# A change to a kernel

A Trainium2 kernel in raw Bass. Each change is traced through the code before it is run; then its result is given, and at the end why.

## The inputs

From the reference program:

~~~python
D_MODEL = 1024
BATCH = 1
SEQ = 256
DEPTH = 1
N_META = 16
BLOCK = 128
LEAD_PAD = BLOCK - N_META
SB_HEAD_DIM = 64
SB_WIDTH = D_MODEL // 2
SB_HEADS = SB_WIDTH // SB_HEAD_DIM
HG_HEAD_DIM = 128
HG_WIDTH = D_MODEL - SB_WIDTH
HG_HEADS = HG_WIDTH // HG_HEAD_DIM
MIX_WIDTH = SB_WIDTH + HG_WIDTH
IN_SPLITS = [SB_WIDTH, SB_WIDTH, SB_WIDTH, HG_WIDTH, HG_WIDTH, HG_WIDTH, HG_WIDTH]
IN_PROJ_WIDTH = sum(IN_SPLITS)
N_GROUPS = 4
EXPERTS_PER_GROUP = 8
N_EXPERTS = N_GROUPS * EXPERTS_PER_GROUP
TOP_K_IN_GROUP = 2
EXPERT_FF = D_MODEL // 2
MOE_BLOCK = 128
EPS = 1e-6
DEPTH_2 = 2
N_MEM = 256
HEAD_DIM = 64
MAIN_W = 3 * D_MODEL // 4
N_HEADS = MAIN_W // HEAD_DIM
MEM_HEADS = 4
MEM_W = D_MODEL - MAIN_W
MEM_HEAD_DIM = MEM_W // MEM_HEADS
MIX_W = MAIN_W + MEM_W
NSA_KV_HEADS = 1
NSA_KV_W = NSA_KV_HEADS * HEAD_DIM
CMP_LEN = 32
CMP_STRIDE = 16
CMP_HIDDEN = 4 * HEAD_DIM
SLC_BLOCK = 64
SLC_TOPK = 16
WINDOW = 512
NSA_Q_CHUNK = 64
FORCE_SCORE = 1.0e4
MOBA_BLOCK = 256
def setup_inputs(seed=0):
    out = dict(first_inputs(seed))
    for name, value in second_inputs(seed + 1).items():
        if name != "x":
            out[name + "_2"] = value
    return out
def setup_inputs(seed=0):
    import zlib
    import numpy as np
    out = dict(_drawn_inputs(seed))
    spreads = {}
    factors = {'hg_gain': 3.282,
     'g_ffn': 2.777,
     'b_router_group': 7.214,
     'b_router_expert': 6.059,
     'g_final': 2.701,
     'a_cmp_pe_k_2': 8.0,
     'a_cmp_w1_k_2': 3.085,
     'a_cmp_w2_k_2': 3.262,
     'a_cmp_pe_v_2': 6.098,
     'a_w_mem_kv_2': 2.828,
     'b_w_mem_kv_2': 2.88,
     'ffn_conv_b_2': 8.0}
    for name, (base, spread) in spreads.items():
        noise = np.random.default_rng([zlib.crc32(name.encode()), seed]).standard_normal(out[name].shape)
        drawn = base * np.exp(spread * noise) if base else spread * noise
        out[name] = jnp.asarray(drawn.astype(out[name].dtype))
    for name, factor in factors.items():
        out[name] = (out[name] * factor).astype(out[name].dtype)
    return out
~~~

## The kernel

This version passes the check below. Parts that the changes do not touch are left out, as marked.

~~~python
from contextlib import ExitStack
import concourse.bass as bass
import numpy as np
from concourse import mybir
F32 = mybir.dt.float32
BF16 = mybir.dt.bfloat16
U8 = mybir.dt.uint8
I32 = mybir.dt.int32
ALU = mybir.AluOpType
ACT = mybir.ActivationFunctionType
AX = mybir.AxisListType
P = 128
T = 256
TB = T // P
D = 1024
KT = D // P
META = 16
S1 = META + T
UNIT = 4096
RING = 6
HALF = 512
# ... lines 22 to 26 left out
HEADS, HD = 12, 64
PAIRS = HEADS // 2
MEM = 256
# ... lines 30 to 33 left out
CMP_PAD = 16
# ... lines 35 to 39 left out
LAST_PAIRS = (STEPS_F - 3, STEPS_F - 2, STEPS_F - 1)
SUM_ORDER = list(range(2, LAST_PAIRS[0])) + [STEPS_F - 1, STEPS_F - 3, STEPS_F - 2]
SLOT_ORDER = (0, 3, 2, 5, 1, 4)
SLOTS = 32
# ... lines 44 to 56 stand in the diff
LATE = 2
A_CUTS = (0, 512, 960, 1444)
DIST_REV = 384
DIST_FWD = 512
FWD_ZERO = (CMP_PAD - 1) * CMP_STRIDE + CMP_LEN - 1
# ... lines 62 to 70 left out
        half = BUCKETS // 2
# ... lines 72 to 79 left out
def ring_units():
    order = [("w_in", c) for c in (4, 3, 0, 1, 2)] + [("scratch", 0), ("w_in", 5), ("w_in", 6), ("w_out", 0), ("w_out", 1)]
    first = {"moe": len(order)}
    order += [("moe", u) for u in range(len(DUO_UNITS))]
# ... lines 84 to 101 left out
class Jobs:
# ... lines 103 to 112 left out
    def bank(self, name, i=0):
# ... lines 114 to 153 left out
        for what, part in beside(i):
            j.add_part(what, part, emptier(what, part))
    for what, part in last_rows():
# ... lines 157 to 205 left out
def build(nc, x, meta_tokens, lb_logits, g_mix, w_in, sb_gain, hg_gain, w_out, g_ffn, w_router_group,
# ... lines 207 to 214 left out
    with ExitStack() as ctx:
        def sb(name, shape, dt=F32):
            return ctx.enter_context(nc.sbuf_tensor(name, shape, dt))
        def sem(name):
            return ctx.enter_context(nc.semaphore(name))
        bank = [ctx.enter_context(nc.psum_tensor(f"bank{i}", [P, HALF], F32)) for i in range(8)]
        ring = sb("ring", [P, RING, UNIT])
        X = sb("X", [P, TB, D])
        R = sb("R", [P, TB, D])
        wide_rows = sb("wide_rows", [P, KT * S1 + 2 * D])
        XT = wide_rows[:, 0:KT * S1].rearrange("p (k t) -> p k t", t=S1)
        rowvec = wide_rows[:, KT * S1:].rearrange("p (a d) -> p a d", d=D)
        arena_and_mem = sb("arena", [P, ARENA + UNIT // 2])
        arena = arena_and_mem[:, 0:ARENA]
        mem_kv = arena_and_mem[:, ARENA:].rearrange("p (a b c) -> p a b c", b=2, c=MEM)
        km, vm = [mem_kv[:, i] for i in range(2)], [mem_kv[:, 2 + i] for i in range(2)]
        ident = sb("ident", [P, P])
        ones = sb("ones", [P, S1])
# ... lines 233 to 239 stand in the diff
        extra = sb("extra", [P, 1], I32)
        iota_i = sb("iota_i", [P, SLOTS], mybir.dt.int32)
        bias36 = sb("bias36", [P, 36])
        gains = sb("gains", [P, KT])
        w_router = sb("w_router", [P, KT, 36])
        w2 = sb("w2", [P, 2, 2, HD])
        def view(at, n, *dims):
            v = arena[:, at:at + n]
            if len(dims) == 2:
                return v.rearrange("p (a b) -> p a b", b=dims[1])
            if len(dims) == 3:
                return v.rearrange("p (a b c) -> p a b c", b=dims[1], c=dims[2])
            return v
        used = [0]
        def take(n, *dims):
            used[0] += n
            assert used[0] <= ARENA, used
            return view(used[0] - n, n, *dims)
        hgk = take(4 * S1, 4, S1)
        logf = take(4 * S1, 4, S1)
        hgq = take(4 * T, 4, T)
        bcum = take(4 * T, 4, T)
        bmeta = take(64, 4, META)
        fmeta = take(64, 4, META)
        at_lev = used[0]
        lev = [take(4 * T, 4, T) for _ in range(2)]
        at_score = used[0]
        score = take(8 * P, 8, P)
        at_hgi = used[0]
        hgi = take(3 * HALF, 3, HALF)
        at_hgg = used[0]
        hgg = take(2 * HALF, 2, HALF)
        S0 = take(HALF)
        S1t = take(HALF)
        sbk = take(4 * S1, 4, S1)
        km_rows = take(HALF)
# ... lines 276 to 281 stand in the diff
        diagonal = R[:, 0, 0:T].rearrange("p (b t) -> p b t", t=P)
        row_share = R[:, 1, 0:T]
        squares, pool_squares = (lev[1][:, :, :].rearrange("p a b -> p (a b)")[:, i * HALF:(i + 1) * HALF] for i in range(2))
        scratch = ring[:, SCRATCH, :]
        sbq = scratch[:, 0:4 * T].rearrange("p (a b) -> p a b", b=T)
        sbmask = scratch[:, 4 * T:4 * T + 2 * S1].rearrange("p (a b) -> p a b", b=S1)
# ... lines 288 to 290 left out
        mem_slot = [n for n, key in enumerate(units) if key == ("mem", 0)][0] % RING
        mem_rows = ring[:, mem_slot, 0:TB * D].rearrange("p (b d) -> p b d", d=D)
        memT = ring[:, mem_slot, TB * D:TB * D + KT * MEM].rearrange("p (k t) -> p k t", t=MEM)
# ... lines 294 to 296 left out
        dist_sb = arena[0:BUCKETS + 1, at_hgi:at_hgi + DIST_REV + DIST_FWD]
        dist_rel = arena[0:BUCKETS + 1, at_hgi + 900:at_hgi + 900 + HEADS]
        dist_out = arena[0:HEADS, at_hgi + 1000:at_hgi + 1000 + DIST_REV + DIST_FWD]
        used[0] = 0
        btab = take(HEADS * T, HEADS, T)
        cbias = view(ARENA - UNIT // 2 - 2 * HEADS * CMP_PAD, 2 * HEADS * CMP_PAD, 2, HEADS * CMP_PAD)
        hidden_F = take(FFT * T, FFT, T)
        at_sums = used[0]
        w_sums = [take(4 * QUARTER, 4, QUARTER) for _ in range(2)] + [view(HEADS * T, 4 * QUARTER, 4, QUARTER)]
        ab = [take(4 * P) for _ in range(3)]
        used[0] = UNIT
# ... lines 308 to 320 stand in the diff
        at_k = used[0]
        kT = take(6 * T, 6, T)
        at_v = used[0]
        vrow = take(2 * 768, 2, 768)
        logit = [take(2 * T, 2, T) for _ in range(LOGITS)]
        at_pT = used[0]
        pT = [take(4 * P) for _ in range(2)]
        vrow0 = view(at_v, 2 * P, 2, P)
        pcT = view(at_v + 2 * P, 3 * T, 3, T)
        vz = view(at_v + 2 * P + 3 * T, 4 * HD, 4, HD)
        pc = view(at_k + 2 * T, 2 * HEADS * 32, 2, HEADS * 32)
        hidT = view(at_k + 2 * T + 768, 4 * 32, 4, 32)
        kz = view(at_k + 2 * T + 896, 2 * CMP_PAD, 2, CMP_PAD)
        hrow = logit[0][:, 0, :]
        shift2 = view(at_pT, 2 * T, 2, T)
# ... lines 336 to 339 left out
            ab[2].rearrange("p (s t) -> p s t", t=P)]
        by_dist = nc.dram_tensor("by_dist", [HEADS, DIST_REV + DIST_FWD], F32).ap()
        by_token = nc.dram_tensor("by_token", [HEADS, P, T], F32).ap()
# ... lines 343 to 349 stand in the diff
        head_ms, head_root = sem("head_ms"), sem("head_root")
        gated_rows, gated_normed, stick_rows = sem("gated_rows"), sem("gated_normed"), sem("stick_rows")
        squared, squares_read = sem("squared"), sem("squares_read")
# ... lines 353 to 356 left out
        pool_step, pool_chain, iota_done = sem("pool_step"), sem("pool_chain"), sem("iota_done")
        dve_step, act_step = sem("dve_step"), sem("act_step")
# ... lines 359 to 371 left out
        moe = {k: sem(f"moe_{k}") for k in ("picks", "gathered", "taken", "gate_up", "silu", "hidden", "turned",
                                            "turned_copied", "down", "row", "extra_known", "gated", "combined")}
        ov = {k: sem(f"over_{k}") for k in ("picks", "loaded", "gathered", "taken", "up", "silu", "hidden", "turned",
                                            "turned_copied", "down", "row", "gated", "done")}
# ... lines 376 to 378 left out
        for ph in ("ffn0", "ffn1"):
            phase_sems[ph] = {k: sem(f"{ph}_{k}") for k in ("tile", "w_sums", "x_sums", "h_sums", "pair_sums", "kept", "summed", "act", "hidden", "used", "first")}
# ... lines 381 to 391 left out
            sem("at_trans"), sem("at_transcopied"), sem("at_out"), sem("at_outcopied"))
        stored = sem("stored")
        zero_ready = sem("zero_ready")
# ... lines 395 to 401 stand in the diff
        def arrivals(n):
            if units[n] == ("mem", 1) or units[n][0] in ("scratch", "none"):
                return 0
            if units[n][0] == "moe":
                return 16 * (DUOS // 2 if units[n][1] < SPARES else DUOS)
            return 32 if units[n][0][:-1] == "ffn_in" else 16
        def use_count(n):
            return sum(arrivals(m) for m in range(n % RING, n + 1, RING))
        emptied = {"A": emptied_a, "V": emptied_v}
        def to_fill(pe, name, i=0):
# ... lines 412 to 415 left out
            return bank[n % jobs.banks]
        def filled(engine, name, i=0):
            n = jobs.number(name, i)
            engine.wait_ge(job_done, n + 1)
            return bank[n % jobs.banks]
# ... lines 421 to 423 left out
        def wait_weights(pe, key):
            n = w_at[key]
            pe.wait_ge(landed[n % RING], use_count(n))
            return ring[:, n % RING, :]
# ... lines 428 to 434 left out
        def width(u):
            _, kind, _, tb, _ = att[u]
# ... lines 437 to 447 left out
        def score_bank(u, seg):
            layer, kind, _, _, _ = att[u]
# ... lines 450 to 479 left out
        def weights_landed(engine, layer, what, j):
            n = ffn_at(layer, what, j)
            engine.wait_ge(landed[n % RING], use_count(n))
# ... lines 483 to 485 left out
        def _(sp):
# ... lines 487 to 516 left out
            def wait_read(n):
# ... lines 518 to 524 left out
                elif what == "moe":
                    sp.wait_ge(moe["down" if c >= 4 else "gate_up"], 2 * (DUOS - 1 if c < SPARES else DUOS))
                elif what[:-1] == "ffn_in":
                    sp.wait_ge(phase_sems["ffn" + what[-1]]["tile"], 2 * c + 2)
                else:
                    ph = phase_sems["ffn" + what[-1]]
                    if 2 * c + 1 < LAST_PAIRS[0]:
                        sp.wait_ge(ph["used"], 2 * c + 2)
                    else:
                        sp.wait_ge(ph["first"], 7)
            def load(n):
# ... lines 536 to 538 left out
                if n >= RING:
                    wait_read(n - RING)
                if what == "mem":
                    sp.dma_start(mem_rows, mem_2[0].rearrange("(b p) d -> p b d", p=P)).then_inc(landed[n % RING], 16)
                    return
                if what[:-1] == "ffn_in":
                    w = ffn_w_in_2[int(what[-1])].rearrange("(k p) (h n) -> p k h n", p=P, h=2)
                    dst = ring[:, n % RING, :].rearrange("p (k h n) -> p k h n", h=2, n=256)
                    for h in range(2):
                        sp.dma_start(dst[:, :, h, :], w[:, :, h, c * 256:(c + 1) * 256]).then_inc(landed[n % RING], 16)
                    return
                elif what[:-1] == "ffn_out":
                    rows = slice(c * 4 * P, min((c + 1) * 4 * P, D_FF))
# ... lines 552 to 558 stand in the diff
                sp.dma_start(dst, src).then_inc(landed[n % RING], 16)
            experts = {"gate": w_expert_gate, "up": w_expert_up, "down": w_expert_down}
# ... lines 561 to 572 stand in the diff
                load(n)
            for layer in range(2):
                sp.dma_start(pack[0:CONV_ROWS, 1 + layer, :],
                             ffn_conv_w_2[layer].rearrange("k (t p) -> (k t) p", p=P)).then_inc(in_pack1, 16)
# ... lines 577 to 586 left out
                sp.dma_start(bias36[:, at:at + n], bass.AP(tensor=v.tensor, offset=v.offset, ap=[[0, P], [1, n]])).then_inc(in_small, 16)
            for kv, v in enumerate((a_cmp_w2_k_2, a_cmp_w2_v_2)):
                sp.dma_start(w2[:, kv, :, :], kmaj(v[0])).then_inc(in_small, 16)
# ... lines 590 to 639 stand in the diff
                        for u in range(6):
                            dst = ring[:, (base + u) % RING, :].rearrange("p (e m) -> p e m", e=1)
                            sp.dma_start(dst, expert(u, i)).then_inc(ov["loaded"], 16)
                sp.wait_ge(ov["done"], more * DUOS + 1)
                for u in range(SPARES, 6):
                    sp.dma_start(ring[:, (base + u) % RING, :], expert(u, DUOS - 1)).then_inc(ov_back, 16)
# ... lines 646 to 650 left out
            for i, (tb, cut) in enumerate(((0, slice(0, D)), (1, slice(0, HALF)), (1, slice(HALF, D)))):
# ... lines 652 to 655 left out
        def _(pe):
            def transposes(name, i, pairs):
                out_bank = to_fill(pe, name, i)
                for (rows, at, n), src in pairs:
                    last = pe.transpose(out_bank[0:rows, at:at + n], src, ident[0:n, 0:n])
                last.then_inc(job_done, 1)
            def product(dst, pairs):
                for k, (lhsT, rhs) in enumerate(pairs):
                    last = pe.matmul(dst, lhsT, rhs, start=k == 0, stop=k == len(pairs) - 1)
                return last
            def keep_awake(n, at):
                for _ in range(n):
                    pe.matmul(bank[at][:, :], zeros[:, 0:P], zeros[:, :], start=True, stop=True)
# ... lines 669 to 708 left out
            def distances(i):
# ... lines 710 to 713 left out
                pe.matmul(b[0:HEADS, 0:n], dist_rel, dist_sb[:, at:at + n], start=True, stop=True).then_inc(job_done, 1)
            def mem_columns(j):
                if j == 0:
                    pe.wait_ge(landed[mem_slot], use_count(w_at["mem", 0]))
                transposes("memT", j, [((P, r * T + tb * P, P), mem_rows[:, tb, (2 * j + r) * P:(2 * j + r + 1) * P])
                                       for r in range(2) for tb in range(TB)])
            def mem_product(name, part):
# ... lines 721 to 725 left out
                if part < 2:
                    pairs = [(w[:, k, m * P:(m + 1) * P], memT[:, k, :]) for k in range(KT)]
                else:
                    pairs = [(memT[:, k, m * P:(m + 1) * P], w[:, k, MEM:2 * MEM]) for k in range(KT)]
                product(b[:, 0:MEM], pairs).then_inc(job_done, 1)
            def w_in_unit(c):
                return wait_weights(pe, ("w_in", c)).rearrange("p (k n) -> p k n", n=HALF)
            def cols_job(name, i, c, wide):
                w = w_in_unit(c)
                b = to_fill(pe, name, i)
                for r in range(1 if wide else 2):
                    m, n, src = (i, S1, slice(0, S1)) if wide else (2 * i + r, T, slice(META, S1))
# ... lines 738 to 833 left out
            def sb_transpose(i):
                tb, h, w, half = sb_unit(i)
                pe.wait_ge(w_ready, i + 1)
                src = beta[i % 3]
# ... lines 838 to 927 left out
            for what, part in last_rows():
                keep_awake({("x2T0", 0): 10, ("mT1", 0): 7, ("x2T1", 0): 13, ("router", 1): 4}.get((what, part), 0), 7)
                other(what, part)
            def rows_from(name, keys, lhs):
                for tb in range(TB):
                    for n, key in enumerate(keys):
# ... lines 934 to 936 left out
            keep_awake(18, 7)
# ... lines 938 to 946 left out
            base = first_unit["moe"]
            def gather(i):
                for k in range(KT):
                    dst = bank[2 + k // 4][:, (k % 4) * P:(k % 4 + 1) * P]
                    last = product(dst, [(R[:, tb, k * P:(k + 1) * P], quad_pick(tb, i)) for tb in range(TB)])
                return last
            def gate_up(e, half, gate_w, up_w):
                for kk in range(KT // 2):
                    k = 4 * half + kk
                    for j, w in enumerate((gate_w, up_w)):
                        for r in range(2):
                            at = DUO * j + SLOTS * r
                            last = pe.matmul(bank[e % 2][at:at + SLOTS, :], xg_tile(e % 2, k)[:, SLOTS * r:SLOTS * r + SLOTS],
# ... lines 960 to 966 stand in the diff
                    last = pe.transpose(bank[e % 2][:, q * DUO:(q + 1) * DUO], by_tile[:, q, :], ident[DUO:P, DUO:P])
                return last
            def outputs(e, half, w):
                for ff in range(2):
                    f = 2 * half + ff
                    for n in range(2):
                        for r in range(2):
                            at = DUO * n + SLOTS * r
                            last = pe.matmul(bank[e % 2][at:at + SLOTS, :], hidden_T[e % 2][:, f * DUO + SLOTS * r:f * DUO + SLOTS * (r + 1)],
                                             w[r][:, ff, n * HALF:(n + 1) * HALF], start=f == 0, stop=f == 3)
                return last
            def combine(e, start=False):
                for tb in range(TB):
                    for n in range(2):
                        half = slice(64 * n, 64 * n + 64)
# ... lines 982 to 1006 stand in the diff
                gate_up(e, half, gate_w, up_w).then_inc(moe["gate_up"], 1)
            def moe_turn(e, i):
                pe.wait_ge(moe["gated"], i + (e // 2 + 1))
                pe.wait_ge(moe["hidden"], i * 2 + (e + 1))
                turn(e).then_inc(moe["turned"], 1)
# ... lines 1012 to 1023 stand in the diff
            def moe_quad(i, first=False):
                moe_gate_up(1, 0, i, first)
                moe_combine(0, i, start=first)
# ... lines 1027 to 1035 left out
            keep_awake(6, 7)
            pe.wait_ge(moe["picks"], 1)
            gather(0).then_inc(moe["gathered"], 1)
            keep_awake(5, 7)
# ... lines 1040 to 1051 left out
            with pe.If(more > 0):
                with pe.Fori(0, more) as p:
                    with pe.Fori(0, DUOS // 2) as i:
                        pe.wait_ge(ov["picks"], p + 1)
                        pe.wait_ge(ov["done"], p * DUOS + i * 2 + 1)
                        gather(i).then_inc(ov["gathered"], 1)
# ... lines 1058 to 1072 stand in the diff
                gather(DUOS // 2 - 1).then_inc(ov["gathered"], 1)
# ... lines 1074 to 1083 stand in the diff
            last.then_inc(sums_ready, 1)
            for j in range(4):
                mem_columns(j)
            pe.wait_ge(y_used, 2)
            keep_awake(12, 7)
            mem_product("mem_a", 0)
            attention = [0]
            def attend(layer):
                mine = [u for u, key in enumerate(att) if key[0] == layer]
                def score_parts(u):
                    _, kind, pair, tb, h = att[u]
                    parts = []
                    for seg in range(2):
                        r = h % 2 if kind == "nsa" else seg
                        half = slice(64 * r, 64 * r + 64)
# ... lines 1099 to 1102 left out
                        dst = bank[score_bank(u, seg)][:, seg * w:(seg + 1) * w] if kind == "nsa" else bank[score_bank(u, seg)][:, 0:w]
                        parts.append((dst, q[:, tb * P:(tb + 1) * P], k[:, 0:w]))
                    return parts
                def scores(together):
                    if att[together[0]][1] == "nsa":
# ... lines 1108 to 1110 left out
                        parts = [score_parts(u) for u in together]
                        for seg in range(2):
                            for dst, q, k in [of_unit[seg] for of_unit in parts]:
# ... lines 1114 to 1128 left out
                def blocks_of(u):
                    _, kind, pair, tb, h = att[u]
# ... lines 1131 to 1143 left out
                def value_parts(u, seg):
                    _, kind, pair, tb, h = att[u]
# ... lines 1146 to 1148 left out
                    pairs = []
# ... lines 1150 to 1167 left out
                def values(together):
# ... lines 1169 to 1178 left out
                    if kind == "nsa":
                        sides = []
                        for u in together:
                            dst, pairs = value_parts(u, 0)
# ... lines 1183 to 1186 left out
                    for u in together:
                        _, last = both_halves(value_parts(u, 0), value_parts(u, 1))
# ... lines 1189 to 1285 left out
            def ffn(layer, name, ahead):
# ... lines 1287 to 1291 left out
                def turned(j, tb):
# ... lines 1293 to 1301 left out
                def up(u):
# ... lines 1303 to 1318 left out
                    if u >= 4:
                        pe.wait_ge(ph["hidden"], u - 3)
# ... lines 1321 to 1325 left out
                    up_sums(u, 1, 1, summed(s, 3), turned(1, 1)).then_inc(ph["tile"], 1)
                def down(p, which):
# ... lines 1328 to 1333 left out
                def pair_summed(p):
# ... lines 1335 to 1337 left out
                    else:
                        pe.wait_ge(ph["pair_sums"], SUM_ORDER.index(p) + 1)
# ... lines 1340 to 1363 left out
                for p in range(LAST_PAIRS[0]):
                    if p % 2 == 0:
                        weights_landed(pe, layer, "out", p // 2)
                    pe.wait_ge(ph["hidden"], 2 * p + 2)
                    if p == 0:
                        pe.wait_ge(ph["summed"], FFT - 1)
                        pe.wait_ge(ph["hidden"], FFT - 3)
# ... lines 1371 to 1378 left out
                    if p == 0:
                        pe.wait_ge(ph["hidden"], FFT - 2)
                    down(p, 6)
                    if p == 1:
                        pe.wait_ge(ph["hidden"], FFT - 1)
                        down(0, 5).then_inc(ph["used"], 1)
                    if p >= 1:
                        down(p, 5).then_inc(ph["used"], 1)
                weights_landed(pe, layer, "out", LAST_PAIRS[0] // 2)
                weights_landed(pe, layer, "out", LAST_PAIRS[-1] // 2)
                pe.wait_ge(ph["hidden"], FFT)
# ... lines 1390 to 1438 left out
        def _(act):
# ... lines 1440 to 1461 left out
            act.activation(small[0:META, 5:6], small[0:META, 2:3], ACT.Sqrt, scale=1.0 / D, bias=small[0:META, 15:16]).then_inc(sq_ready, 1)
# ... lines 1463 to 1574 left out
            def empty_normed(name, gain, bias):
                for tb in range(TB):
                    for j in range(2 - tb):
                        b = filled(act, name, 2 * tb + j)
                        for r in range(4):
                            k = 4 * j + r
                            dst, src = XT[:, k, tb * P:(tb + 1) * P], b[:, r * P:(r + 1) * P]
                            if bias is None:
                                last = act.activation(dst, src, ACT.Copy, scale=gain[:, k:k + 1])
                            else:
                                last = act.activation(dst, src, ACT.Identity, scale=cols[:, gain + k:gain + k + 1],
# ... lines 1586 to 1593 left out
            def silu(e):
                return act.activation(gact[e % 2][DUO:P, :], bank[e % 2][0:DUO, :], ACT.Silu)
            def turned(e):
                return act.activation(turned_sb[e % 2], bank[e % 2][:, :], ACT.Copy)
# ... lines 1598 to 1604 stand in the diff
                if not first:
                    act.wait_ge(moe["combined"], i * 2 + (e - 1))
                turned(e).then_inc(moe["turned_copied"], 1)
# ... lines 1608 to 1619 left out
            with act.If(more > 0):
                with act.Fori(0, more) as p:
                    with act.Fori(0, DUOS // 2) as i:
                        for r in range(2):
                            count = p * DUOS + i * 2 + (r + 1)
                            act.wait_ge(ov["up"], count)
                            silu(r).then_inc(ov["silu"], 1)
                            act.wait_ge(ov["turned"], count)
                            turned(r).then_inc(ov["turned_copied"], 1)
# ... lines 1629 to 1682 left out
            def attend(layer):
# ... lines 1684 to 1691 left out
                def trans(u):
# ... lines 1693 to 1696 left out
                    act.activation(pT[u % 2][:, 0:n], bank[turned_bank(u)][:, 0:n], ACT.Copy).then_inc(at_tc, 1)
# ... lines 1698 to 1757 left out
        def _(dve):
# ... lines 1759 to 1766 left out
            dve.memset(arena[BUCKETS:BUCKETS + 1, at_hgi + 900:at_hgi + 900 + HEADS], NEG).then_inc(dist_ready, 1)
# ... lines 1768 to 1777 left out
            ts(sm(3, 1), sm(0, 1), 1.0 / D, EPS, ALU.mult, ALU.add).then_inc(stat_ready, 1)
# ... lines 1779 to 1899 left out
            def stick_arrived(tb):
                rows = R[:, tb, 0:HALF]
                dve.wait_ge(wT_used, SB_HEADS * (tb + 1))
                if tb == 0:
                    dve.tensor_copy(rows, bank[4 + tb][:, :]).then_inc(stick_rows, 1)
# ... lines 1905 to 1927 left out
            def mixed_scaled(tb):
                dve.wait_ge(mix_sq, tb + 1)
                ts(sm(8 + tb, 1), sm(6 + tb, 1), 1.0 / D, EPS, ALU.mult, ALU.add).then_inc(mix_ms, 1)
# ... lines 1931 to 1974 left out
            def columns_last(name, i, columns):
                b = filled(dve, name, i)
                gain, bias = columns
                for r in range(4):
                    k = 4 + r
                    dst, src = XT[:, k, P:2 * P], b[:, r * P:(r + 1) * P]
# ... lines 1981 to 2035 left out
            def picks(experts):
                at = slice(experts.start * SLOTS, experts.stop * SLOTS)
                n = experts.stop - experts.start
                for tb in range(TB):
                    last = tt(pick[:, tb, at].rearrange("p (e s) -> p e s", s=SLOTS),
                              sm(900, SLOTS).unsqueeze(1).broadcast_to([P, n, SLOTS]),
                              pos[:, tb * EXPERTS + experts.start:tb * EXPERTS + experts.stop].unsqueeze(2).broadcast_to([P, n, SLOTS]),
                              ALU.is_equal)
                return last
            picks(slice(0, 4)).then_inc(moe["picks"], 1)
            picks(slice(4, EXPERTS)).then_inc(moe["picks"], 1)
# ... lines 2047 to 2059 left out
            def take_gathered(j):
                dst = xg[:, :, :].rearrange("p r (k s) -> p k r s", s=DUO)
                for r in range(2):
                    last = tt(dst[:, 4 * j:4 * j + 4, r, :],
                              bank[2 + j][:, :].rearrange("p (k r s) -> p k r s", r=2, s=DUO)[:, :, r, :],
# ... lines 2065 to 2071 stand in the diff
                for tb in range(TB):
                    for c in range(2):
                        last = tt(gated[:, tb, :].rearrange("p (r c x s) -> p c r x s", r=2, c=2, x=2)[:, c],
                                  quad_pick(tb, i).rearrange("p (r x s) -> p r x s", r=2, x=2),
# ... lines 2076 to 2082 left out
            def moe_gated(quad, i):
                dve.wait_ge(moe["turned"], i * 2 + 2 * quad)
                gates_of(i + quad).then_inc(moe["gated"], 1)
            def moe_hidden(e, i, first=False):
                dve.wait_ge(moe["silu"], i * 2 + (e + 1))
                if not first:
                    dve.wait_ge(moe["turned"], i * 2 + (e - 1))
                hidden(e).then_inc(moe["hidden"], 1)
            def moe_row(e, i, first=False):
                dve.wait_ge(moe["down"], i * 4 + (2 * e + 2))
# ... lines 2093 to 2112 left out
            with dve.If(more > 0):
# ... lines 2114 to 2117 left out
                with dve.Fori(0, more) as p:
# ... lines 2119 to 2121 left out
                    picks(slice(0, EXPERTS)).then_inc(ov["picks"], 1)
                    with dve.Fori(0, DUOS // 2) as i:
# ... lines 2124 to 2129 left out
                        for r in range(2):
                            count = p * DUOS + i * 2 + (r + 1)
                            dve.wait_ge(ov["silu"], count)
                            hidden(r).then_inc(ov["hidden"], 1)
                            dve.wait_ge(ov["down"], count)
# ... lines 2135 to 2138 left out
                picks(slice(0, EXPERTS)).then_inc(ov["picks"], 1)
# ... lines 2140 to 2152 left out
            for tb in range(TB):
                dve.wait_ge(sq_ready, 4 + tb)
                ts(sm(12 + tb, 1), sm(10 + tb, 1), 1.0 / D, EPS, ALU.mult, ALU.add).then_inc(stat_ready, 1)
# ... lines 2156 to 2173 left out
            for tb in range(TB):
# ... lines 2175 to 2180 left out
                tt(heads(lc), heads(lc), sm(564, HEADS).unsqueeze(2).broadcast_to([P, HEADS, CMP_PAD]), ALU.subtract).then_inc(cmp_e, 1)
# ... lines 2182 to 2188 left out
                tt(pc[:, tb, :].rearrange("p (h n) -> p h n", n=32)[:, :, 0:CMP_PAD], heads(lc),
                   sm(576, HEADS).unsqueeze(2).broadcast_to([P, HEADS, CMP_PAD]), ALU.mult).then_inc(cmp_x, 1)
                dve.wait_ge(cmp_x, tb + 1)
            def attend(layer):
                mine = [u for u, key in enumerate(att) if key[0] == layer]
                dve.wait_ge(tables_in, 16 * 3)
                def biased(u):
                    _, kind, pair, tb, h = att[u]
# ... lines 2197 to 2204 left out
                    else:
                        for seg in range(2):
                            dve.wait_ge(at_l, done - 1 + seg)
                            dst, src = logit[u % LOGITS][:, seg, 0:w], bank[score_bank(u, seg)][:, 0:w]
# ... lines 2209 to 2216 left out
                def row_scale(u):
                    _, kind, pair, tb, h = att[u]
# ... lines 2219 to 2225 left out
                def outputs(u):
                    g, _ = group_of(u)
                    if groups[g][-1] != u:
                        return
                    _, kind, pair, _, _ = att[u]
                    dve.wait_ge(at_o, u + 1)
                    k = (PAIRS if kind == "mem" else 0) + pair
                    dve.tensor_copy(headT[:, k, :], bank[output_bank(u)][:, 0:T]).then_inc(at_oc, 1)
# ... lines 2234 to 2252 left out
            def layer_norm(k, add, turned=None, turned_sums=None, halves=((0, 1), (0, 1))):
# ... lines 2254 to 2264 left out
                def last_rows_out(tb):
# ... lines 2266 to 2270 left out
                    parts = [slice(0, D)] if tb == 0 else [slice(0, HALF), slice(HALF, D)]
# ... lines 2272 to 2303 left out
                first = phase_sems[name]["first"]
# ... lines 2305 to 2347 left out
            def ffn(layer):
# ... lines 2349 to 2367 left out
                def gate(u):
                    dve.wait_ge(act2[name], u + 1)
                    tt(hidden_F[:, u, :], hidden_F[:, u, :], up_banks[layer][u % 4][1][:, T:2 * T], ALU.mult).then_inc(ph["hidden"], 1)
                def pair_summed(p):
# ... lines 2372 to 2375 left out
                    dve.wait_ge(ph["used"], 4 if p == STEPS_F - 1 else p - 1)
                    dve.wait_ge(ph["hidden"], 2 * p + 2)
# ... lines 2378 to 2403 left out
        def _(pool):
# ... lines 2405 to 2422 left out
            pool.iota(iota_i[:, :], pattern=[[1, SLOTS]], base=0, channel_multiplier=0).then_inc(iota_done, 1)
# ... lines 2424 to 2447 left out
            pool.dma_start(by_token, bass.AP(tensor=by_dist.tensor, offset=P - 1,
                                             ap=[[row, HEADS], [-1, P], [1, T]])).then_inc(expanded, 16)
            pool.dma_start(by_block, bass.AP(tensor=by_dist.tensor, offset=DIST_REV + FWD_ZERO - (CMP_LEN - 1),
                                             ap=[[row, HEADS], [-CMP_STRIDE, CMP_PAD], [1, T]])).then_inc(expanded, 16)
# ... lines 2452 to 2468 left out
            pool.dma_start(ctmp[:, 0, :], blocks_flat[0:P, :]).then_inc(tables_in, 16)
            pool.dma_start(ctmp[0:64, 1, :], blocks_flat[P:P + 64, :]).then_inc(tables_in, 16)
            def load_rowvec(*vectors):
                for i, v in enumerate(vectors):
                    src = bass.AP(tensor=v.tensor, offset=v.offset, ap=[[0, P], [1, D]])
                    pool.dma_start(rowvec[:, i, :], src).then_inc(rowvec_in, 16)
            pool.wait_ge(moe["down"], 2 * DUOS)
# ... lines 2476 to 2489 left out
            def ffn(layer, normed_rows, *vectors):
# ... lines 2491 to 2503 left out
                def hidden_summed(p):
                    s = hidden_sums(p)
                    block = lambda j, tb: hidden_F[:, 2 * p + j, tb * P:(tb + 1) * P]
                    pool.wait_ge(ph["hidden"], 2 * p + 2)
# ... lines 2508 to 2544 left out
        "b_w_out_2", "ln1_g_2", "ln1_b_2", "ln2_g_2", "ln2_b_2", "ffn_w_in_2", "ffn_conv_w_2", "ffn_conv_b_2",
        "ffn_w_out_2")
def kernel(**inputs):
    import numpy as _np
# ... lines 2549 to 2555 stand in the diff
        arrays[f"in_{name}"] = a
        args[name] = nc.dram_tensor(f"in_{name}", a.shape, _mybir.dt.from_np(a.dtype), kind="ExternalInput").ap()
    args["out"] = nc.dram_tensor("out_0", (1, T, D), F32, kind="ExternalOutput").ap()
# ... lines 2559 to 2561 left out
~~~

## The check

Each version is built for the chip and then run in the instruction-level simulator with its race detector on. The run must end, and the outputs must be finite and agree with the reference within bounds. A version can fail by a data race, a semaphore race, a deadlock, NaN or inf, wrong values, a read of memory that it has not written, or a refusal by the build. The simulator fills memory that was never written with NaN and refuses most reads of bytes that still belong to an earlier tile.

## Change 1, to the kernel above

~~~diff
--- before.py
+++ after.py
@@ -44,13 +44,15 @@
 DUO = 2 * SLOTS
 DUOS = EXPERTS // 2
 DUO_UNITS = ("gate", "gate", "up", "up", "down", "down")
+FIRST_DUO = (("gate", 1), ("up", 1), ("down", 0), ("down", 1), ("gate", 0), ("up", 0))
 PASSES = T // SLOTS
-SPARES = 3
+SPARES = 4
 ALPHA = 4.0 ** 0.25
 EPS, LN_EPS = 1e-6, 1e-5
 NEG = -1e30
 TINY = 1e-30
-ARENA = 15100
+ARENA = 17340
+DMA_SCRATCH = 8192
 SCRATCH = 5
 LOGITS = 6
 LAG = 4
@@ -233,7 +235,6 @@
         zeros = sb("zeros", [P, HALF], BF16)
         by_slice = sb("by_slice", [P, META])
         level_mask = sb("level_mask", [P, 8, P], U8)
-        level_maskf = sb("level_maskf", [P, P])
         cols = sb("cols", [P, PACK_ROWS + 2 * LAYER_ROWS])
         small = sb("small", [P, 964])
         tri = sb("tri", [P, P])
@@ -276,6 +277,7 @@
         at_beta = used[0]
         beta = [take(S1) for _ in range(3)]
         keep = [take(S1 + 1) for _ in range(3)]
+        level_maskf = take(P)
         meta = arena[0:META, at_beta:at_beta + D]
         pack = view(at_hgg + HALF, 3 * P, 3, P)
         junk = view(at_lev, D)
@@ -308,13 +310,13 @@
         pick = take(TB * EXPERTS * SLOTS, TB, EXPERTS * SLOTS)
         xg = take(2 * KT * DUO, 2, KT * DUO)
         gact = [take(HALF) for _ in range(2)]
-        hid = [take(HALF) for _ in range(2)]
         turned_sb = [take(HALF) for _ in range(2)]
         hidden_T = [v[:, 0:256] for v in turned_sb]
         give = [v[:, 256:HALF] for v in turned_sb]
         gated = take(TB * 4 * DUO, TB, 4 * DUO)
         yrow = [take(HALF) for _ in range(2)]
-        ctmp = take(2 * T, 2, T)
+        at_spare = used[0]
+        ctmp = view(at_spare - 2 * T, 2 * T, 2, T)
         used[0] = HEADS * T
         qT = take(6 * T, 6, T)
         qmT = take(2 * T, 2, T)
@@ -343,7 +345,7 @@
         by_block = nc.dram_tensor("by_block", [HEADS, CMP_PAD, T], F32).ap()
         expanded = sem("expanded")
         spare_in = [sem(f"spare_in{i}") for i in range(SPARES)]
-        last_halves_in = sem("last_halves_in")
+        last_upper_in, last_down_in = sem("last_upper_in"), sem("last_down_in")
         landed = [sem(f"landed{i}") for i in range(RING)]
         in_x, in_mem, in_small, in_dist = sem("in_x"), sem("in_mem"), sem("in_small"), sem("in_dist")
         in_pack, in_pack1 = sem("in_pack"), sem("in_pack1")
@@ -395,7 +397,10 @@
         slices_ready = sem("slices_ready")
         half_unit = UNIT // 2
         at_xt = KT * S1 - half_unit
-        spare = [wide_rows[:, at_xt:at_xt + UNIT], arena_and_mem[:, ARENA - half_unit:ARENA + half_unit], arena[:, 0:UNIT]]
+        assert at_spare + UNIT <= ARENA - half_unit - 2 * HEADS * CMP_PAD
+        spare = [wide_rows[:, at_xt:at_xt + UNIT], arena_and_mem[:, ARENA - half_unit:ARENA + half_unit], arena[:, 0:UNIT],
+                 arena[:, at_spare:at_spare + UNIT]]
+        spare_loads = (2, 1, 1, 1)
         w_at = {}
         for n, key in enumerate(units):
             w_at[key] = n
@@ -552,7 +557,9 @@
                     src = kmaj(ffn_w_out_2[int(what[-1]), rows, :])
                     dst = slot(n, src.shape[1], src.shape[2])
                 elif what == "moe":
-                    dst, src = ring[:, n % RING, :], expert(c, 0)
+                    name, half = FIRST_DUO[c]
+                    dst = ring[:, n % RING, :].rearrange("p (r m) -> p r m", r=2)
+                    src = experts[name][0].rearrange("e (p k) n -> p e (k n)", p=P)[:, 0:2, half * half_unit:(half + 1) * half_unit]
                 else:
                     src = simple[what](c)
                     dst = slot(n, src.shape[1], src.shape[2])
@@ -561,12 +568,16 @@
             def expert(u, pair, part=slice(0, UNIT)):
                 one = 2 * pair + u % 2
                 return experts[DUO_UNITS[u]][0].rearrange("e (p k) n -> p e (k n)", p=P)[:, one if isinstance(one, int) else bass.ds(one, 1), part]
+            def place_of(u, spared):
+                return (spare[u], spare_in[u]) if spared else (ring[:, (base + u) % RING, :], landed[(base + u) % RING])
             def next_unit(u, pair, spared):
-                dst, arrived = (spare[u], spare_in[u]) if spared else (ring[:, (base + u) % RING, :], landed[(base + u) % RING])
+                dst, arrived = place_of(u, spared)
                 src = expert(u, pair)
                 sp.dma_start(dst if isinstance(pair, int) else dst.rearrange("p (e m) -> p e m", e=1), src).then_inc(arrived, 16)
             def used_up(u, pairs):
                 sp.wait_ge(moe["down" if u >= 4 else "gate_up"], pairs * 2)
+            def part_of(half):
+                return slice(half * half_unit, (half + 1) * half_unit)
             sp.dma_start(X[:, :, :], x[0].rearrange("(b p) d -> p b d", p=P)).then_inc(in_x, 16)
             sp.dma_start(meta[:, :], meta_tokens).then_inc(in_x, 16)
             for n in range(SCRATCH):
@@ -590,50 +601,52 @@
             for n in range(SCRATCH, first_unit["moe"]):
                 load(n)
             base = first_unit["moe"]
-            def spare_half(u, half):
-                part = slice(half * half_unit, (half + 1) * half_unit)
-                sp.dma_start(spare[u][:, part], expert(u, 1, part)).then_inc(spare_in[u], 16)
-            spare_half(1, 1)
+            def first_half(half):
+                sp.dma_start(spare[0][:, part_of(half)], expert(0, 1, part_of(half))).then_inc(spare_in[0], 16)
+            next_unit(1, 1, True)
             for u in (0, 2, 3):
                 load(base + u)
             sp.wait_ge(job_done, jobs.number("ohg", 1) + 1)
-            spare_half(2, 0)
-            spare_half(2, 1)
+            next_unit(2, 1, True)
             load(base + 1)
-            spare_half(1, 0)
-            spare_half(0, 1)
+            next_unit(3, 1, True)
+            first_half(1)
             for u in (4, 5):
                 load(base + u)
             sp.wait_ge(job_done, jobs.number("router", 1) + 1)
-            spare_half(0, 0)
+            first_half(0)
+            sp.wait_ge(moe["gate_up"], 1)
             for u in range(SPARES, 6):
-                used_up(u, 1)
                 next_unit(u, 1, False)
-            def odd_pair(i, parts=6):
-                for u in range(parts):
+            for u, (name, half) in enumerate(FIRST_DUO[:SPARES]):
+                sp.wait_ge(moe["down" if name == "down" else "gate_up"], half + 1)
+                next_unit(u, 2, False)
+            for u in range(SPARES, 6):
+                used_up(u, 2)
+                next_unit(u, 2, False)
+            def odd_pair(i):
+                for u in range(6):
                     used_up(u, i * 2 + (0 if u < SPARES else 1))
                     next_unit(u, i * 2 + 1, u < SPARES)
             def even_pair(i):
                 for u in range(6):
                     used_up(u, i * 2 + (1 if u < SPARES else 2))
                     next_unit(u, i * 2 + 2, False)
-            even_pair(0)
             with sp.Fori(1, DUOS // 2 - 1) as i:
                 odd_pair(i)
                 even_pair(i)
-            odd_pair(DUOS // 2 - 1, 4)
-            for half in range(2):
-                part = slice(half * half_unit, (half + 1) * half_unit)
-                for u in (4, 5):
-                    used_up(u, DUOS - 1)
-                    n = base + u
-                    sp.dma_start(ring[:, n % RING, part], expert(u, DUOS - 1, part)).then_inc(last_halves_in if half else landed[n % RING], 16)
+            for units_of, pairs, upper_in in (((0, 1, 2, 3), DUOS - 2, last_upper_in), ((4, 5), DUOS - 1, last_down_in)):
+                for half in range(2):
+                    for u in units_of:
+                        used_up(u, pairs)
+                        dst, arrived = place_of(u, u < SPARES)
+                        sp.dma_start(dst[:, part_of(half)], expert(u, DUOS - 1, part_of(half))).then_inc(upper_in if half else arrived, 16)
             sp.wait_ge(moe["extra_known"], 1)
             more = sp.value_load(extra[0:1, 0:1], min_val=0, max_val=PASSES - 1)
             with sp.If(more > 0):
                 for n in range(base + SPARES, base + 6):
                     sp.wait_ge(landed[n % RING], use_count(n))
-                sp.wait_ge(last_halves_in, 32)
+                sp.wait_ge(last_down_in, 32)
                 with sp.Fori(0, more) as p:
                     with sp.Fori(0, DUOS) as i:
                         sp.wait_ge(ov["done"], p * DUOS + i + 1)
@@ -960,7 +973,7 @@
                                              w[r][:, kk, :], start=k == 0, stop=k == KT - 1)
                 return last
             def turn(e):
-                by_tile = hid[e % 2][DUO:P, :].rearrange("p (f q) -> p q f", q=4)
+                by_tile = gact[e % 2][DUO:P, :].rearrange("p (f q) -> p q f", q=4)
                 for tb in range(TB):
                     pe.transpose(bank[e % 2][:, 256 + tb * P:256 + (tb + 1) * P], gated[:, tb, e % 2 * P:(e % 2 + 1) * P], ident[:, :])
                 for q in range(4):
@@ -982,25 +995,42 @@
                         last = pe.matmul(bank[4 + 2 * tb + n][:, :], give[e % 2][half, tb * P:(tb + 1) * P], yrow[e % 2][half, :],
                                          start=start, stop=False)
                 return last
+            def rows_of(v, name):
+                return v.rearrange("p (k n) -> p k n", n=D if name == "down" else HALF)
             def weights(e, u, half):
-                buffer = spare[u] if e % 2 and u < SPARES else ring[:, (base + u) % RING, :]
-                return buffer[:, half * half_unit:(half + 1) * half_unit].rearrange("p (k n) -> p k n", n=D if u >= 4 else HALF)
-            def arrived(e, u, i):
+                v = spare[u] if e % 2 and u < SPARES else ring[:, (base + u) % RING, :]
+                return [rows_of(v[:, half * half_unit:(half + 1) * half_unit], DUO_UNITS[u])]
+            def of_pair(e, name, half):
+                if e == "first":
+                    v = ring[:, (base + FIRST_DUO.index((name, half))) % RING, :]
+                    return [rows_of(v[:, r * half_unit:(r + 1) * half_unit], name) for r in range(2)]
+                u = DUO_UNITS.index(name)
+                return weights(e, u, half) + weights(e, u + 1, half)
+            def arrived(e, name, half, i):
+                if e == 0:
+                    u = FIRST_DUO.index((name, half))
+                    pe.wait_ge(landed[(base + u) % RING], use_count(base + u - RING) + 16)
+                    return
+                if half == 1:
+                    if e == DUOS - 1:
+                        pe.wait_ge(*((last_down_in, 32) if name == "down" else (last_upper_in, 64)))
+                    return
                 if e == DUOS - 1:
                     e, i = 1, DUOS // 2 - 1
-                if e % 2 and u < SPARES:
-                    pe.wait_ge(spare_in[u], i * 16 + 32)
-                    return
-                loads = e + 1 if u >= SPARES else e // 2 + 1
-                pe.wait_ge(landed[(base + u) % RING], i * (32 if u >= SPARES else 16) + (use_count(base + u - RING) + 16 * loads))
+                for u in [u for u in range(6) if DUO_UNITS[u] == name]:
+                    if e % 2 and u < SPARES:
+                        pe.wait_ge(spare_in[u], i * 16 + 16 * spare_loads[u])
+                    else:
+                        loads = e + 1 if u >= SPARES else e // 2 + 1
+                        pe.wait_ge(landed[(base + u) % RING], i * (32 if u >= SPARES else 16) + (use_count(base + u - RING) + 16 * loads))
             def moe_gather(quad, i):
                 pe.wait_ge(moe["taken"], i * 2 + 2 * quad)
                 gather(i + quad).then_inc(moe["gathered"], 1)
             def moe_gate_up(e, half, i, first=False):
-                gate_w, up_w = [[weights(e, u + r, half) for r in range(2)] for u in (0, 2)]
+                gate_w, up_w = [of_pair(e or "first", name, half) for name in ("gate", "up")]
+                for name in ("gate", "up"):
+                    arrived(e, name, half, i)
                 if half == 0:
-                    for u in range(4):
-                        arrived(e, u, i)
                     pe.wait_ge(moe["taken"], i * 2 + 2 * (e // 2) + 2)
                     if not first:
                         pe.wait_ge(moe["row"], i * 2 + (e - 1))
@@ -1012,12 +1042,11 @@
             def moe_down(e, i):
                 for half in range(2):
                     if half == 0:
-                        for u in (4, 5):
-                            arrived(e, u, i)
                         pe.wait_ge(moe["turned_copied"], i * 2 + (e + 1))
                     elif e == DUOS - 1:
-                        pe.wait_ge(last_halves_in, 32)
-                    outputs(e, half, [weights(e, 4 + r, half) for r in range(2)]).then_inc(moe["down"], 1)
+                        keep_awake(3, 0)
+                    arrived(e, "down", half, i)
+                    outputs(e, half, of_pair(e or "first", "down", half)).then_inc(moe["down"], 1)
             def moe_combine(e, i, start=False):
                 pe.wait_ge(moe["row"], i * 2 + (e + 1))
                 combine(e, start).then_inc(moe["combined"], 1)
@@ -1058,15 +1087,16 @@
                         pe.wait_ge(ov["taken"], p * (DUOS // 2) + i + 1)
                         for r in range(2):
                             pe.wait_ge(ov["loaded"], p * (96 * DUOS) + i * 192 + 96 * (r + 1))
-                            of_pair = lambda u, half: [weights(0, u + one, half) for one in range(2)]
-                            gate_up(r, 0, of_pair(0, 0), of_pair(2, 0))
-                            gate_up(r, 1, of_pair(0, 1), of_pair(2, 1)).then_inc(ov["up"], 1)
+                            for half in range(2):
+                                last = gate_up(r, half, of_pair(0, "gate", half), of_pair(0, "up", half))
+                            last.then_inc(ov["up"], 1)
                             pe.wait_ge(ov["gated"], p * (DUOS // 2) + i + 1)
                             pe.wait_ge(ov["hidden"], p * DUOS + i * 2 + (r + 1))
                             turn(r).then_inc(ov["turned"], 1)
                             pe.wait_ge(ov["turned_copied"], p * DUOS + i * 2 + (r + 1))
-                            outputs(r, 0, of_pair(4, 0))
-                            outputs(r, 1, of_pair(4, 1)).then_inc(ov["down"], 1)
+                            for half in range(2):
+                                last = outputs(r, half, of_pair(0, "down", half))
+                            last.then_inc(ov["down"], 1)
                             pe.wait_ge(ov["row"], p * DUOS + i * 2 + (r + 1))
                             combine(r).then_inc(ov["done"], 1)
                 pe.wait_ge(ov["picks"], more + 1)
@@ -1074,10 +1104,15 @@
                 pe.wait_ge(ov["taken"], more * (DUOS // 2) + 1)
                 pe.wait_ge(ov["gated"], more * (DUOS // 2) + 1)
                 pe.wait_ge(ov_back, 16 * (6 - SPARES))
+            keep_awake(4, 0)
             moe_gate_up(e, 0, 0)
+            keep_awake(6, 0)
             moe_gate_up(e, 1, 0)
+            keep_awake(5, 0)
             moe_turn(e, 0)
+            keep_awake(2, 0)
             moe_down(e, 0)
+            keep_awake(3, 0)
             moe_combine(e, 0)
             for y in range(4):
                 last = pe.matmul(bank[4 + y][:, :], zeros[:, 0:P], zeros[:, :], start=False, stop=True)
@@ -1598,7 +1633,7 @@
             def moe_silu(e, i, first=False):
                 act.wait_ge(moe["gate_up"], i * 4 + (2 * e + 2))
                 if not first:
-                    act.wait_ge(moe["hidden"], i * 2 + (e - 1))
+                    act.wait_ge(moe["turned"], i * 2 + (e - 1))
                 silu(e).then_inc(moe["silu"], 1)
             def moe_turned(e, i, first=False):
                 act.wait_ge(moe["turned"], i * 2 + (e + 1))
@@ -2065,7 +2100,7 @@
                               gains[:, 4 * j:4 * j + 4].unsqueeze(2).broadcast_to([P, 4, DUO]), ALU.mult)
                 return last
             def hidden(e):
-                return tt(hid[e % 2][DUO:P, :], gact[e % 2][DUO:P, :], bank[e % 2][DUO:P, :], ALU.mult)
+                return tt(gact[e % 2][DUO:P, :], gact[e % 2][DUO:P, :], bank[e % 2][DUO:P, :], ALU.mult)
             def row(e):
                 return dve.tensor_copy(yrow[e % 2], bank[e % 2][:, :])
             def gates_of(i):
@@ -2549,7 +2584,7 @@
     import concourse.bacc as _bacc
     from concourse import mybir as _mybir
     from concourse.bass_utils import run_bass_kernel_spmd as _run
-    nc = _bacc.Bacc("TRN2", target_bir_lowering=False, num_devices=1)
+    nc = _bacc.Bacc("TRN2", target_bir_lowering=False, num_devices=1, dynamic_dma_scratch_size=DMA_SCRATCH)
     arrays, args = {}, {}
     for name in _INS + ("dist_onehot",):
         a = bucket_table() if name == "dist_onehot" else _np.ascontiguousarray(inputs[name])
~~~

### Trace

1. The hunks in order.
   - Constants: `SPARES` 3 to 4, new `FIRST_DUO`, `ARENA` 15100 to 17340, `DMA_SCRATCH = 8192`.
   - `level_maskf` moves into the arena after `keep`.
   - `hid` goes. `ctmp` becomes a view over the last 512 words before `at_spare`.
   - `last_halves_in` splits into `last_upper_in` and `last_down_in`.
   - `spare[3]` and `spare_loads` are new.
   - SP: pair 0 is loaded by halves, and the load order and last pair are rewritten.
   - PE: `turn` reads `gact`; `of_pair` and `arrived` are rewritten; `keep_awake(…, 0)` is added around the last duo.
   - ACT: `moe_silu` waits on `turned`. DVE: `hidden` works in place.
   - Build: a smaller DMA scratch.

2. Does the space fit? In bytes per partition:
   - ring 98304, X 8192, R 8192, wide_rows 16896, arena 19388·4 = 77552: 209136.
   - ident 512, ones 1088, zeros 1024, by_slice 64, level_mask 1024, small 3856, tri 512: 217216.
   - extra, iota, bias36, gains, w_router, w2 add 4+128+144+32+1152+1024 = 2484: 219700.
   - The Trainium skill (SBUF) gives 224 KiB, 229376. Less 8192 scratch this is about 221,000, leaving about 1,300 for `cols`, or about 330 columns.
   - `PACK_ROWS` and `LAYER_ROWS` are on omitted lines. The change itself is +8960 − 512 − 8192 = +256 bytes. No overflow is shown, but the total cannot be closed.

3. Arena positions in the MoE phase, with EXPERTS 32: pick 4096..6144, xg to 7168, gact to 8192, turned_sb to 9216, gated to 9728, yrow to 10752. So `at_spare` is 10752. The assert asks 10752 + 4096 = 14848 <= 17340 − 2048 − 384 = 14908, which holds. `spare[1]` starts at 15292 and `cbias` occupies 14908..15292. `spare[3]` touches neither.

4. Early-phase arena: hgk and logf to 2176, hgq and bcum to 4224, metas to 4352, lev to 6400, score to 7424, hgi to 8960, hgg to 9984, S0 to 10496, S1t to 11008, sbk to 12096, km_rows to 12608, beta to 13424, keep to 14243, level_maskf to 14371. `meta` is 12608..13632, so it misses level_maskf. `spare[1]`, at 15292 and up plus mem_kv, misses every printed early tile, so the immediate `next_unit(1, 1, True)` is safe against those.

5. Does `spare[3]` (10752..14848) arrive over live S1t, sbk, beta, keep or level_maskf? It is issued after `sp.wait_ge(job_done, jobs.number("ohg", 1) + 1)` and after `load(base + 1)`. Unit 11 sits in slot 5, so its `wait_read(5)` awaits the scratch unit's readers (sbq, sbmask). The old `spare_half(1, 0)` wrote 13052..15100 at this point, over beta and keep. S1t and level_maskf feed the ohg products, and sbk feeds the stick scores. The branch of `wait_read` for the scratch unit is omitted; the printed `ohg` wait comes after the consumers of S1t and level_maskf in the data flow, and for sbk the order rests on the omitted branch.

6. Pair 0 layout. Unit u holds both experts' half for `FIRST_DUO[u]`: destination `(r m)`, m = 2048; source experts 0:2, the chosen half. `of_pair("first", …)` slices r·2048, matching. Gate rows are 2048/512 = 4 and down rows 2048/1024 = 2, matching `kk` and `ff`. Readers wait on `use_count(base + u - RING) + 16`, exactly this load. Half 1 performs its own wait. Closed.

7. Can SP overwrite pair 0 early? Units 4 and 5 hold gate and up half 0. They are reloaded with pair 1 after `moe["gate_up"], 1`. Units 0 and 1 (half 1) wait for gate_up 2; unit 2 waits for down 1; unit 3 waits for down 2. Each is the last reader. Units 4 and 5 then take pair 2 after down 4. Closed.

8. Counts relative to base.
   - Pair 1: spare[0] receives two halves, 32; the others 16. This matches `spare_loads = (2, 1, 1, 1)`. Unit 4 has 32 and the wait is 16·2.
   - Pair 2: units 0..3 have 32, and `e // 2 + 1` gives 2. Units 4 and 5 have 48 for a wait of 48.
   - Pair 3 (i=1, e=1): spare[0] 48 for 16+32; unit 4 64 for 32+32.
   - Pair 15: spare[0] is 32 + 6·16 + 16 = 144, wait 7·16 + 32 = 144. Unit 4 is 256, wait 224 + 32. Upper halves add 64 and the wait is 64; down halves add 32 and the wait is 32.

   No wait exceeds its supply.

9. Reuse in the loop: `odd_pair(i)` writes spares after pair 2i−1 is used (`i * 2` pairs done). `even_pair(i)` writes ring 0..3 after 2i+1 pairs. The final group uses DUOS−2 = 14, when spare pair 13 is finished, and 15 for ring 4 and 5. Later refills wait for gate_up 30 for c < 4: with SPARES = 4 the ring copy of unit 3 was last read by pair 14. `arrivals` gives 8 for units 0..3 and 16 for 4 and 5, matching.

10. Is `e == 0` ever met with i above 0? `moe_quad` opens with `moe_gate_up(1, 0, i, first)` and `moe_combine(0, i)`, so duo 0's gate_up and down precede the quad. Its other calls are partly omitted; that opening implies e = 1 and 2. The overflow path uses `of_pair(0, …)`, which selects ordinary unit layout.

11. `gact` in place. Silu writes partitions 64..127, `hidden` rewrites them, `turn` reads them. The next silu on that parity waits for `turned` e−1, covering duo e−2; `hidden` has the same wait. In the overflow path silu waits `ov["up"]`, which the PE raises after the previous same-parity turn in its ordered matmul stream. The operands are equally shaped with one PSUM input, which the Trainium skill (PSUM) permits.

12. `keep_awake(…, 0)` writes bank 0 beside duo 15, which uses bank 1. Could DVE still read duo 14's bank 0? Only duo 15's combine follows the If, so duo 14's stands earlier, on omitted lines, with `pe.wait_ge(moe["row"], …)` for duo 14. The overflow combines wait for rows too. ACT's copy from bank 0 precedes that row. The skill makes a bank collision an error, but no concurrent reader is visible here.

13. `ctmp` now equals yrow[1], 10240..10752. Pool loads it in the printed `pool.dma_start(ctmp[:, 0, :], …)`, before `pool.wait_ge(moe["down"], 2 * DUOS)`. Its preceding wait and its reader are omitted. A load between the last gate_up and the last combine would race with yrow[1]. A load and read before the first odd row would be safe, and the assert that keeps `cbias` clear of `spare[3]` fits that reading. The new place also covers S0 and S1t instead of sbk and km_rows. No failure can be shown from printed lines; this remains the main exposure.

14. The scratch halves on Pool. The Trainium skill (hangs) warns of too many descriptors for the carveout. `by_token` has 12·128 = 1536 rows of 1 KiB, and the table loads are smaller or similar. With 16-byte descriptors over 16 partitions of 8192 bytes there is room for about 8192 on each side, over all 16 SDMA engines together.

15. Forecast: no certain fault emerges. Ranked risks are a space refusal through the unprinted `cols` widths, then a race on `ctmp` against yrow[1] or S1t. The riskiest printed new access is the early reload of units 4 and 5, closed by `sp.wait_ge(moe["gate_up"], 1)`. The counts of step 8 agree exactly, so a pass is expected.

Verdict before the run: it passes the check (chance of passing: 73 in 100).

### Result

The version passed the check. It also gave the right result on a Trainium2 chip.

## Why change 1 passed

A near version failed with a data race:

~~~text
RaceCondition: Single-core race (core 0)
WRITE(arena) without proper synchronization with prior op WRITE(arena) which is Pool instruction #29, but this WRITE is only synchronized with Pool instructions through #5.
Prior Instruction I-8620 :  PL TensorScalarAffineSelect wait:S[pool_chain]>=15 out=[dt.float32@arena_set+5376:[[19388, 128], [1, 128]]] in=[R[Pool_zero], dt.float32@arena_set+5376:[[19388, 128], [1, 128]]] base=0 pattern=[[-64, 2], [0, 64]] channel_multiplier=1 compare_op=AluOpType.is_ge fill_value=nan  update:S[pool_chain]++1
[cut]
~~~

From that version to this one:

~~~diff
--- before.py
+++ after.py
@@ -278,8 +278,8 @@
         beta = [take(S1) for _ in range(3)]
         keep = [take(S1 + 1) for _ in range(3)]
+        level_maskf = take(P)
         meta = arena[0:META, at_beta:at_beta + D]
         pack = view(at_hgg + HALF, 3 * P, 3, P)
         junk = view(at_lev, D)
-        level_maskf = view(at_lev + D, P)
         diagonal = R[:, 0, 0:T].rearrange("p (b t) -> p b t", t=P)
         row_share = R[:, 1, 0:T]
~~~

The easiest place to break was the new home of `level_maskf`, which the kernel before this change held in its own tensor. Pool fills it early with a chain of selects while other engines fill the rest of the arena. `level_maskf = take(P)` gives it words 14243..14371, which no other early-phase `take` shares. `meta` ends at 13632 and `spare[1]` starts at 15292. Among the printed views whose range can be computed, only the later load of `spare[3]` (10752..14848) covers it; the ranges of `hidden_F`, `w_sums` and `ab` rest on `FFT` and `QUARTER`, which are not printed. That load stands behind the `ohg` wait, and the race detector accepted it.

The near version had `level_maskf = view(at_lev + D, P)`. `at_lev` is 4352 and `D` is 1024, so the view starts at 5376, the first word of `lev[1]` and of `squares`. The message names a Pool TensorScalarAffineSelect that writes 128 words at `arena_set+5376`. A later arena write was ordered only through Pool instruction #5, while the select is #29. That writer is not named; it writes words that `lev[1]` and its alias `squares` also cover. `junk`, 4352..5376, ends just below.

The deciding rule comes from the message: a write to bytes that Pool wrote must be ordered after that Pool write. Here separate bytes remove the need between Pool's mask and `lev[1]`.

The trace in hindsight. The forecast was right. Step 4 decided the point the near version exposes: it places `lev` up to 6400 and `level_maskf` at 14243..14371, though it never asks what sharing `lev` would cost. Step 5 (`wait_read` and the consumers before the `ohg` wait), step 10 (the omitted calls of the quad), step 12 (where duo 14's combine stands) and step 13 (Pool's wait and the reader of `ctmp`) rested on left-out lines. The result settles the space doubt of step 2, and in the simulator the order of the `spare[3]` load and of `ctmp` against `yrow[1]` and `S1t`. The right result on a chip supports the reduced scratch of step 14 for this run. The overflow path is not shown to have run.

To carry over. When a tensor of its own moves into a shared arena, compute its word range and list every view over those words. Then check that each engine writing them is ordered, directly or through other engines, after every earlier instruction that wrote or read them through another view, or give it words that no concurrent view uses.
